# A change to a kernel

A Trainium2 kernel in raw Bass. Each change is traced through the code before it is run; then its result is given, and at the end why.

## The inputs

From the reference program:

~~~python
D_MODEL = 1024
BATCH = 1
SEQ = 512
DEPTH = 2
PLE_DIM = 256
A_HEADS = 8
A_HEAD_DIM = 64
IDX_HEADS = 4
IDX_DIM = 64
TOPK_MAX = 256
B_HEADS = 8
B_NOPE = 64
B_ROPE = 32
B_V = 64
Q_LORA = 384
KV_LORA = 256
C_CH = 512
CONV_W = 31
N_BRANCH = 3
BRANCH_W = 512
FF = (8 * D_MODEL + 3 * 256 - 1) // (3 * 256) * 256
ROPE_THETA = 10000.0
Q_BLOCK = 128
LN_EPS = 1e-5
RMS_EPS = 1e-6
ALPHA = (2 * DEPTH) ** 0.25
OUT_SCALE = (8 * DEPTH) ** -0.25
IN_SIZES = (A_HEADS * A_HEAD_DIM, A_HEAD_DIM, A_HEAD_DIM,
            IDX_HEADS * IDX_DIM, IDX_DIM, IDX_HEADS,
            Q_LORA, KV_LORA, B_ROPE,
            2 * C_CH,
            N_BRANCH * D_MODEL)
IN_SPLITS = tuple(int(v) for v in np.cumsum(IN_SIZES)[:-1])
N_IN = int(sum(IN_SIZES))
kernel_name = "hybrid_dsa_mla_conformer_deepnorm"
_drawn_inputs = setup_inputs
def setup_inputs(seed: int = 0) -> dict:
    key = jax.random.key(seed)
    ks = jax.random.split(key, 24)
    f32 = jnp.float32
    nrm = lambda k, shp, sc: jax.random.normal(k, shp, f32) * sc
    L, D = DEPTH, D_MODEL
    offset = jax.random.randint(ks[2], (BATCH, 1), 0, SEQ, dtype=jnp.int32)
    return {
        "x": nrm(ks[0], (BATCH, SEQ, D), 1.0),
        "p": nrm(ks[1], (DEPTH, BATCH, SEQ, PLE_DIM), 1.0),
        "positions": offset + jnp.arange(SEQ, dtype=jnp.int32)[None, :],
        "w_in": nrm(ks[3], (L, D, N_IN), D ** -0.5),
        "b_gate": nrm(ks[4], (L, N_BRANCH, D), 0.02),
        "q_norm_g": 1.0 + nrm(ks[5], (L, Q_LORA), 0.02),
        "w_uq": nrm(ks[6], (L, Q_LORA, B_HEADS * (B_NOPE + B_ROPE)), Q_LORA ** -0.5),
        "kv_norm_g": 1.0 + nrm(ks[7], (L, KV_LORA), 0.02),
        "w_ukv": nrm(ks[8], (L, KV_LORA, B_HEADS * (B_NOPE + B_V)), KV_LORA ** -0.5),
        "conv_w": nrm(ks[9], (L, CONV_W, C_CH), CONV_W ** -0.5),
        "conv_b": nrm(ks[10], (L, C_CH), 0.02),
        "conv_ln_g": 1.0 + nrm(ks[11], (L, C_CH), 0.02),
        "conv_ln_b": nrm(ks[12], (L, C_CH), 0.02),
        "w_branch": nrm(ks[13], (L, N_BRANCH, BRANCH_W, D), BRANCH_W ** -0.5 * OUT_SCALE),
        "w_out": nrm(ks[14], (L, D, D), D ** -0.5 * OUT_SCALE),
        "ln1_g": 1.0 + nrm(ks[15], (L, D), 0.02),
        "ln1_b": nrm(ks[16], (L, D), 0.02),
        "w_ffn_in": nrm(ks[17], (L, D, 2 * FF), D ** -0.5),
        "w_ffn_out": nrm(ks[18], (L, FF, D), FF ** -0.5 * OUT_SCALE),
        "w_ple_gate": nrm(ks[19], (L, D, D), D ** -0.5),
        "w_ple_proj": nrm(ks[20], (L, PLE_DIM, D), PLE_DIM ** -0.5 * OUT_SCALE),
        "ln2_g": 1.0 + nrm(ks[21], (L, D), 0.02),
        "ln2_b": nrm(ks[22], (L, D), 0.02),
    }
def setup_inputs(seed=0):
    import zlib
    import numpy as np
    out = dict(_drawn_inputs(seed))
    spreads = {}
    factors = {'b_gate': 8.0,
     'q_norm_g': 8.0,
     'w_uq': 3.286,
     'kv_norm_g': 8.0,
     'conv_b': 8.0,
     'conv_ln_g': 8.0,
     'conv_ln_b': 8.0}
    for name, (base, spread) in spreads.items():
        noise = np.random.default_rng([zlib.crc32(name.encode()), seed]).standard_normal(out[name].shape)
        drawn = base * np.exp(spread * noise) if base else spread * noise
        out[name] = __import__('jax').numpy.asarray(drawn.astype(out[name].dtype))
    for name, factor in factors.items():
        out[name] = (out[name] * factor).astype(out[name].dtype)
    return out
~~~

## The kernel

This version passes the check below. Parts that the changes do not touch are left out, as marked.

~~~python
from contextlib import ExitStack
import numpy as np
import concourse.bass as bass
from concourse import mybir
ALU = mybir.AluOpType
ACT = mybir.ActivationFunctionType
F32 = mybir.dt.float32
F32R = mybir.dt.float32r
I32 = mybir.dt.int32
P = 128
D = 1024
S = 512
L = 2
NT = S // P
DK = D // P
PLE = 256
AH, AD = 8, 64
IH, ID = 4, 64
TOPK = min(256, S // 4)
BH, BN, BR, BV = 8, 64, 32, 64
BQ = BN + BR
QL, KVL = 384, 256
CC, CW = 512, 31
CK = CC // P
FF = (8 * D + 3 * 256 - 1) // (3 * 256) * 256
FK = FF // P
# ... lines 27 to 37 left out
C_CKV = C_CQ + QL
C_KR = C_CKV + KVL
# ... lines 40 to 45 left out
TOKEN_GROUPS = [("idx", 452, 2, 4), ("cq", 416, 2, 4), ("ckv", 256, 4, 2), ("qa", 512, 2, 4)]
TOKEN_GROUPS += [("uq", 192, 3, 1)] * 4 + [("ukv", 512, 2, 1)] * 2
G_KI, G_KA, G_VA, G_WI = 256, 320, 384, 448
T_CONV = 14
T_U = T_CONV + 4
T_GATE = T_U + 6 + 4
GATES = 3 * DK
T_BR = T_GATE + GATES
T_OUT = T_BR + 12
T_PP = T_OUT + DK
# ... lines 56 to 63 stand in the diff
WS = 4
STAT = (0, 6)
FIRST = 452
EARLY = 2
START = 1
# ... lines 69 to 75 left out
UNITS = 2 * AH * NT
# ... lines 77 to 85 left out
SELECT_ROUNDS, SELECT_FRONT = TOPK // 8, 12
SELECT = [(k, part, qt) for k in range(SELECT_ROUNDS) for part in range(2) for qt in range(NT - 1, 0, -1)]
SELECT_LATE = SELECT[6 * SELECT_FRONT:]
# ... lines 89 to 99 left out
    steps = [("rope", 0), ("prep", ("B", 0))]
# ... lines 101 to 136 left out
BANKED = list(BANK_AT)
# ... lines 138 to 143 left out
def ready_at(unit):
    half = UNITS // 2
# ... lines 146 to 150 left out
for _q, _after in enumerate(([("tile", T_CONV + 2)], [("first half", T_CONV + 3)], [("tile", T_CONV + 3)])):
    FRONT += [("scratch", SCRATCH_T + IH * _q + _h) for _h in range(IH)] + _after
FRONT += [("tile", t) for t in range(T_U, T_GATE)]
CONV_PLACE = {}
# ... lines 155 to 161 stand in the diff
VS_PG = VS_LN1 + V_LN1
VS_FI = VS_PG + 2 * V_PG
VS_LN2 = VS_FI + FK // 2 * V_FI
V_LAYER = VS_LN2 + V_LN2
class Steps:
    def __init__(self, engine, semaphore):
        self.engine, self.semaphore, self.base, self.n = engine, semaphore, 0, 0
    def stage(self, base):
        self.base, self.n = base, 0
    def done(self, instruction):
        instruction.then_inc(self.semaphore, 1)
        self.n += 1
    def wait(self, back=0):
        self.engine.wait_ge(self.semaphore, self.base + (self.n - back))
    def end(self, name, n):
        assert self.n == n, f"{name} has {self.n} steps"
def build(nc, x_t, ple_t, pos, freq, weights, params, out):
    with ExitStack() as ctx:
# ... lines 180 to 182 left out
        def sem(name):
            return ctx.enter_context(nc.semaphore(name))
        xh = sb("xh", 0, [P, DK, S], F32R)
        xl = sb("xl", 16384, [P, DK, S], F32R)
        wraw = sb("wraw", 32768, [P, 2, TILE])
        wh = sb("wh", 40960, [P, WS, TILE], F32R)
        wl = sb("wl", 57344, [P, WS, TILE], F32R)
        ident = sb("ident", 73728, [P, P])
        ones_d = sb("ones_d", 74240, [P, P])
# ... lines 192 to 241 left out
        hh = sb("hh", A0 + 0, [P, FK, S], F32R)
        hl = sb("hl", A0 + 45056, [P, FK, S], F32R)
# ... lines 244 to 248 left out
        sums = [sb("sums0", A0 + 34368, [P, 2, S]), sb("sums1", A0 + 106496, [P, 2, S])]
        sq = [sb("sq0", A0 + 54848, [P, 2, S]), sb("sq1", A0 + 110592, [P, 2, S])]
        ones_1 = sb("ones_1", A0 + 127520, [P, P])
# ... lines 252 to 256 left out
        eps_ln = small[:, 24:25]
        warm = small[:, 25:26]
        mean4, var4, scale4 = small[:, 48:52], small[:, 52:56], small[:, 56:60]
# ... lines 260 to 264 left out
        psum = ctx.enter_context(nc.psum_tensor("banks", [P, 8, 512], F32))
        raw_loaded = [sem("raw_loaded0"), sem("raw_loaded1")]
        hi_ready, lo_ready, tile_used = sem("hi_ready"), sem("lo_ready"), sem("tile_used")
# ... lines 268 to 272 left out
        par_loaded, ple_loaded, out_stored = sem("par_loaded"), sem("ple_loaded"), sem("out_stored")
# ... lines 274 to 284 left out
        conv_done, stat_ready, centered_c, squared_c, sd_c, z_conv, th_ready, y2_ready = (
            sem("conv_done"), sem("stat_ready"), sem("centered_c"), sem("squared_c"), sem("sd_c"), sem("z_conv"),
            sem("th_ready"), sem("y2_ready"))
        y_high, y_low, branch_out, merged, merged_high, merged_low = (
            sem("y_high"), sem("y_low"), sem("branch_out"), sem("merged"), sem("merged_high"), sem("merged_low"))
        u_ready, shift_sum, shift_ready, shifted, squared, sum_ready, sq_summed = (
            sem("u_ready"), sem("shift_sum"), sem("shift_ready"), sem("shifted"), sem("squared"), sem("sum_ready"),
            sem("sq_summed"))
# ... lines 293 to 298 stand in the diff
            sem("p_high"), sem("p_low"), sem("pp_out"), sem("ple_th"), sem("h_done"), sem("ffn_th"), sem("ffn_s"),
            sem("ffn_high"))
        vec = sem("vec")
        passed = sem("passed")
        def width(qt):
# ... lines 304 to 309 stand in the diff
            return hconv[:, j, CW - 1:CW - 1 + S]
        def column(name, j):
            return par[:, PAR[name] + j:PAR[name] + j + 1]
        block = ctx.enter_context(nc.Block())
        @block.sync
        def _(sp):
            for t in range(2):
                sp.dma_start(wraw[:, t, :], weights[t]).then_inc(raw_loaded[t], 16)
                for j in range(2 * t, DK if t else 2):
                    sp.dma_start(u[:, j], x_t[:, j]).then_inc(x_loaded[j], 16)
            sp.wait_ge(first_low, 1)
            def load(t, tile):
                sp.wait_ge(lo_ready, tile - 1)
                sp.dma_start(wraw[:, t, :], weights[bass.ds(tile, 1)].rearrange("a p n -> (a p) n")).then_inc(
                    raw_loaded[t], 16)
# ... lines 325 to 334 stand in the diff
            nc.gpsimd.memset(causal[:], 0.0).then_inc(zeroed, 1)
            nc.gpsimd.memset(ones_d[:], 1.0 / D).then_inc(consts_ready, 1)
            nc.gpsimd.memset(ones_c[:], 1.0 / CC).then_inc(consts_ready, 1)
            nc.gpsimd.memset(ones_1[:], 1.0).then_inc(consts_ready, 1)
            nc.gpsimd.memset(eps_ln, LN_EPS).then_inc(consts_ready, 1)
# ... lines 340 to 363 left out
        for g, (name, ncol, nk, tiles) in enumerate(TOKEN_GROUPS):
# ... lines 365 to 372 left out
        def _(act):
# ... lines 374 to 388 left out
            def attention(layer, first):
                units, turns = layer * UNITS, layer * TURNS
                def arrived(kind, n, part=""):
                    act.wait_ge(turned, turns + (TURN_AT[(kind, n, part)] + 1))
# ... lines 393 to 428 left out
                for kind, n in STEPS:
# ... lines 430 to 448 left out
                    elif kind == "slot" and n in Y_SPLIT:
                        c = Y_SPLIT[n]
                        if c == 0:
# ... lines 452 to 475 stand in the diff
            act.wait_ge(raw_loaded[0], 16)
            nc.scalar.activation(wh[:, 0, 0:FIRST], wraw[:, 0, 0:FIRST], ACT.Copy).then_inc(first_high, 1)
            input_high(0)
            nc.scalar.activation(wh[:, 0, FIRST:TILE], wraw[:, 0, FIRST:TILE], ACT.Copy).then_inc(hi_ready, 1)
# ... lines 480 to 490 left out
            for layer in range(L):
                first = layer * TILES
                for kind, n in FRONT:
                    if kind == "first half":
                        continue
                    if kind == "tile":
# ... lines 497 to 503 stand in the diff
                                ple_loaded, 16)
                        if n in tile_group:
                            g, k = tile_group[n]
                            name, ncol, _, tiles = TOKEN_GROUPS[g]
                            if k == tiles - 1:
                                act.wait_ge(tile_used, first + (n + 1 + START))
# ... lines 510 to 601 left out
                for k in range(DK):
# ... lines 603 to 605 left out
                    elif k == 0:
                        act.wait_ge(h_done, layer * (DK + FK) + 2)
                    gate(T_PG + k, first, 2 + k // 2 * 2 % 6 + k % 2, th[:, k % 2, :], 0.0, ple_th)
                with act.Fori(0, FK // 2) as i:
                    for c in range(2):
                        high(T_FI + 2 * c + LEAD, first + i * 4)
                        act.wait_ge(h_done, layer * (DK + FK) + i * 2 + (DK + c + 1))
                        gate(T_FI + 2 * c, first + i * 4, 4 + 2 * c, th[:, c, :], 0.0, ffn_th)
                        high(T_FI + 2 * c + 1 + LEAD, first + i * 4)
# ... lines 615 to 638 stand in the diff
                nc.tensor.matmul(out, wh_, xh_, start=start, stop=False)
                nc.tensor.matmul(out, wh_, xl_, start=False, stop=False)
                return nc.tensor.matmul(out, wl_, xh_, start=False, stop=stop)
            def arrived(t, first):
                pe.wait_ge(lo_ready, first + (t + 1))
            def project(t, first, src_h, src_l, nk, outs, ready=None, ks=None):
# ... lines 645 to 648 left out
                lw = wl[:, t % WS, 0:nk * n].rearrange("p (k n) -> p k n", k=nk)
                for c, bank in enumerate(outs):
                    for k in ks:
                        if ready is not None and c == 0:
                            ready(k)
                        last = three(psum[:, bank, :], h[:, k, c * P:c * P + P], lw[:, k, c * P:c * P + P],
# ... lines 655 to 657 left out
            def group(t, layer, first):
                g, part = tile_group[t]
                name, ncol, nk, tiles = TOKEN_GROUPS[g]
                if part == 0:
                    if g >= 2:
                        pe.wait_ge(group_out, layer * 40 + 4 * (g - 1))
                    if g == 4:
                        pe.wait_ge(scratch_act, layer * SCRATCH + SCRATCH)
# ... lines 666 to 672 stand in the diff
                src_h, src_l, k0 = (xh, xl, 0) if g < 4 else (ch, cl, 0 if name == "uq" else 3)
                h = wh[:, t % WS, 0:nk * ncol].rearrange("p (k n) -> p k n", k=nk)
                lw = wl[:, t % WS, 0:nk * ncol].rearrange("p (k n) -> p k n", k=nk)
# ... lines 676 to 683 stand in the diff
                        th_, tl_ = src_h[:, k0 + k, b * P:b * P + P], src_l[:, k0 + k, b * P:b * P + P]
                        nc.tensor.matmul(o, th_, h[:, kk], start=(k == 0), stop=False)
# ... lines 686 to 691 stand in the diff
                if 4 <= n - 4 < SCRATCH_T:
                    pe.wait_ge(c_low, layer * 5 + (n - 7))
# ... lines 694 to 717 left out
            def attention(layer, first):
# ... lines 719 to 779 left out
                for kind, n in STEPS:
# ... lines 781 to 802 left out
                    elif kind == "value":
                        value(n)
# ... lines 805 to 838 stand in the diff
                    arrived(T_PP + q, first)
                    if q == 0:
# ... lines 841 to 844 left out
                lw = wl[:, q % WS, 0:4 * P].rearrange("p (k n) -> p k n", k=2)
                for k in range(2):
                    last = three(psum[:, 4 + 2 * (q % 2) + c, :], h[:, k, c * P:c * P + P], lw[:, k, c * P:c * P + P],
# ... lines 848 to 851 left out
            pe.sem_inc(tile_used, START)
            pe.wait_ge(consts_ready, 8)
            for _ in range(14):
                nc.tensor.matmul(psum[:, 7, 0:P], ones_c[:], ident[:], start=True, stop=True)
            pe.sem_inc(passed, 1)
            for layer in range(L):
                first = layer * TILES
# ... lines 859 to 864 stand in the diff
                        j, value = CONV_PLACE[n]
                        if n == T_CONV:
# ... lines 867 to 871 left out
                        half = {"first half": range(DK // 2), "tile": range(DK // 2 if n == T_CONV + 3 else 0, DK)}[kind]
# ... lines 873 to 881 left out
                for q in range(12):
# ... lines 883 to 899 left out
                    src_l = yl[2][:, :, CW - 1:CW - 1 + S] if br == 2 else yl[br]
# ... lines 901 to 903 left out
                def side_by_side(t, bank, src_h, src_l, ready):
                    for c in range(2):
                        arrived(t + c, first)
                    for kk in range(DK):
                        ready(kk)
                        cols = slice(kk * P, kk * P + P)
                        for c in range(2):
                            last = three(psum[:, bank + c, :], wh[:, (t + c) % WS, cols], wl[:, (t + c) % WS, cols],
                                         src_h[:, kk], src_l[:, kk], kk == 0, kk == DK - 1)
                            if kk == DK - 1:
                                last.then_inc(tile_used, 1)
# ... lines 915 to 924 stand in the diff
                norm(layer, 0, lambda: embedding(0, 0, layer, first), lambda: embedding(0, 1, layer, first))
                for q in range(1, 4):
# ... lines 927 to 933 stand in the diff
                    if k == 6:
                        pe.wait_ge(ple_th, layer * DK + (2 + 2))
                    side_by_side(T_PG + k, 2 + k % 6, xh, xl, x_block if k == 0 else lambda kk: None)
                pe.wait_ge(ple_th, layer * DK + (6 + 2))
                pe.sem_inc(passed, 1)
                with pe.Fori(0, FK // 2) as i:
                    for c in range(2):
# ... lines 941 to 954 stand in the diff
            steps = Steps(dve, vec)
            def rope(x, heads, half, c0, dst, done, count):
                x1, x2 = x[:, :, :, 0:half], x[:, :, :, half:2 * half]
                c = cos[:, :, c0:c0 + half].unsqueeze(2).to_broadcast([P, NT, heads, half])
# ... lines 959 to 1025 left out
            def attention(layer, last_conv_input):
# ... lines 1027 to 1088 left out
                for slot in range(UNITS + NORM_LAG):
# ... lines 1090 to 1105 left out
                    if slot == KEEP_SLOT:
                        steps.wait()
                        steps.done(v.tensor_scalar(keep_bias[:], work[:], -2e38, NEG, ALU.is_gt, ALU.mult))
                    if slot == KA_SLOT:
                        dve.wait_ge(ka_high, layer + 1)
                        v.tensor_tensor(ka_l[:], ka_t[:], ka_h[:].bitcast(F32), ALU.subtract).then_inc(ka_ready, 1)
                    if slot in Y_SPLIT:
                        c = Y_SPLIT[slot]
# ... lines 1114 to 1122 stand in the diff
                    v.tensor_tensor(u[:, j], u[:, j], psum[:, 2 + j % 2, :], ALU.add).then_inc(u_ready, 1)
# ... lines 1124 to 1130 stand in the diff
                steps.wait()
                for j in range(4):
                    arrive(j)
                    start(2 * j + 2)
                    start(2 * j + 3)
                    steps.wait()
# ... lines 1137 to 1141 left out
                for j in range(DK):
                    ins = v.scalar_tensor_tensor(u[:, j], psum[:, 0, :], -2.0, u[:, j], ALU.mult, ALU.add)
                    if j < 4:
                        ins.then_inc(shifted, 1)
# ... lines 1146 to 1148 left out
                steps.done(v.tensor_tensor(total, u[:, 0], u[:, 1], ALU.add))
                steps.wait()
# ... lines 1151 to 1157 stand in the diff
                    if j < DK - 1:
                        steps.done(ins)
                        steps.wait()
                    else:
# ... lines 1162 to 1188 stand in the diff
                            steps.wait(back=min(EARLY - 1, DK - 1 - j))
                        v.scalar_tensor_tensor(u[:, j], u[:, j], column(g, j), scale, ALU.mult,
# ... lines 1191 to 1198 stand in the diff
            for layer in range(L):
                first = layer * TILES
# ... lines 1201 to 1362 left out
                with dve.Fori(0, FK // 2) as i:
                    steps.stage(layer * V_LAYER + i * V_FI + VS_FI)
                    for c in range(2):
# ... lines 1366 to 1368 left out
                        steps.wait()
                        dve.wait_ge(tile_used, first + i * 4 + (T_FI + 2 * c + 2 + START))
                        v.tensor_tensor(tc, tc, psum[:, 5 + 2 * c, :], ALU.mult).then_inc(ffn_s, 1)
                        dve.wait_ge(ffn_high, layer * FK + i * 2 + (c + 1))
                        hhj, hlj = [a[:, bass.ds(i * 2 + c, 1), :].rearrange("p a n -> p (a n)") for a in (hh, hl)]
                        v.scalar_tensor_tensor(hlj, tc, 0.5, hhj.bitcast(F32), ALU.mult,
# ... lines 1375 to 1381 stand in the diff
def token_tiles(w, ncol, nk):
    k = w.shape[0] // P
    a = w.reshape(k // nk, nk, P, ncol).transpose(0, 2, 1, 3).reshape(k // nk, P, nk * ncol)
# ... lines 1385 to 1388 left out
def weight_tiles(w_in, w_uq, w_ukv, w_branch, w_out, w_ffn_in, w_ffn_out, w_ple_gate, w_ple_proj):
# ... lines 1390 to 1393 left out
    tiles = [token_tiles(idx, 452, 2), token_tiles(cq, 416, 2), token_tiles(cols(C_CKV, C_KR), 256, 4),
# ... lines 1395 to 1406 left out
    tiles.append(feature_tiles(w_out, P))
    tiles.append(padded(feature_tiles(w_ple_proj, 2 * P)))
    tiles.append(feature_tiles(w_ple_gate, P))
# ... lines 1410 to 1420 stand in the diff
           w_branch, w_out, ln1_g, ln1_b, w_ffn_in, w_ffn_out, w_ple_gate, w_ple_proj, ln2_g, ln2_b):
    import concourse.bacc as bacc
# ... lines 1423 to 1429 left out
    tiles = np.concatenate([weight_tiles(*[w[i] for w in ws]) for i in range(L)], axis=0)
# ... lines 1431 to 1448 left out
    args = [nc.dram_tensor(n, a.shape, mybir.dt.from_np(a.dtype), kind="ExternalInput").ap()
            for n, a in arrays.items()]
    args.append(nc.dram_tensor("out", _OUT, F32, kind="ExternalOutput").ap())
# ... lines 1452 to 1455 left out
~~~

## The check

Each version is built for the chip and then run in the instruction-level simulator with its race detector on. The run must end, and the outputs must be finite and agree with the reference within bounds. A version can fail by a data race, a semaphore race, a deadlock, NaN or inf, wrong values, a read of memory that it has not written, or a refusal by the build. The simulator fills memory that was never written with NaN and refuses most reads of bytes that still belong to an earlier tile.

## Change 1, to the kernel above

~~~diff
--- before.py
+++ after.py
@@ -56,8 +56,18 @@
 T_PG = T_PP + 4
 T_FI = T_PG + DK
 T_FO = T_FI + 2 * FK
-PARTS = -(-FK // DK)
-TILES = T_FO + PARTS * DK
+HALVES = 2
+HALF = S // HALVES
+WHOLE = DK - 2
+DOWN = [(j, k, None) for j in range(WHOLE) for k in range(FK)]
+DOWN += [(j, k, half) for half in range(HALVES) for j in range(WHOLE, DK) for k in range(FK)]
+DOWN_TILES = -(-len(DOWN) // DK)
+DOWN_AT = {(j, half): n for n, (j, k, half) in enumerate(DOWN) if k == FK - 1}
+SQUARES_AT = {11: (0, 1, 2, 3), 14: (4,), 17: (5,)}
+HALF_SQUARES_AT = {20: ((6, 0),), 22: ((7, 0),), 27: ((6, 1),)}
+SUMS_AT, SPREAD_AT = DOWN_AT[(DK - 1, 0)] + 10, DOWN_AT[(DK - 1, 0)] + 22
+OTHER_AT = 5
+TILES = T_FO + DOWN_TILES
 assert TILES % 4 == 0
 TILE = 1024
 LEAD = 3
@@ -155,7 +165,7 @@
 for _j in range(CK):
     for _v in range(2):
         CONV_PLACE[(T_CONV if _j < 2 else T_U + 2) + 2 * _j + _v] = (_j, _v)
-V_FRONT, V_ATTN, V_CONV, V_LN1, V_LN2, V_PG, V_FI = 133 - len(SELECT_LATE), 121 + UNITS + len(SELECT_LATE), 5, 37, 21, 8, 2
+V_FRONT, V_ATTN, V_CONV, V_LN1, V_LN2, V_PG, V_FI = 133 - len(SELECT_LATE), 121 + UNITS + len(SELECT_LATE), 5, 37, 33, 8, 2
 VS_ATTN = V_FRONT
 VS_CONV = VS_ATTN + V_ATTN
 VS_LN1 = VS_CONV + V_CONV
@@ -293,6 +303,7 @@
         mean_ready, sq_ready, var_ready, warmed, sd_ready, diag_ready, spread, mean_spread = (
             sem("mean_ready"), sem("sq_ready"), sem("var_ready"), sem("warmed"), sem("sd_ready"), sem("diag_ready"),
             sem("spread"), sem("mean_spread"))
+        u_half, sq_half, sq_half_summed = sem("u_half"), sem("sq_half"), sem("sq_half_summed")
         z_ready, x_high, x_ready, z_full = (
             sem("z_ready"), sem("x_high"), sem("x_ready"), sem("z_full"))
         p_high, p_low, pp_out, ple_th, h_done, ffn_th, ffn_s, ffn_high = (
@@ -304,6 +315,12 @@
             return (qt + 1) * P
         def wide(qt):
             return sum(width(q) for q in range(1, qt))
+        def split_at(layer, n, half=0):
+            return layer * 3 * DK + DK * (n + half)
+        def stat(layer, n, half=0):
+            return layer * (1 + HALVES) + n + half
+        def columns_of(half):
+            return slice(HALF * half, HALF * half + HALF)
         def gate_at(g, j):
             return (ga, gb)[g][:, j] if g < 2 else gc[j // 4][:, j % 4]
         def conv(j):
@@ -325,10 +342,11 @@
             with sp.Fori(1, L * TILES // 2) as m:
                 for t in range(2):
                     load(t, m * 2 + t)
-            for j in range(DK):
-                sp.wait_ge(z_full, j + 1)
-                sp.dma_start(out[:, j], u[:, j]).then_inc(out_stored, 16)
-            sp.wait_ge(out_stored, 16 * DK)
+            for half in range(HALVES):
+                for j in range(DK):
+                    sp.wait_ge(z_full, DK * half + j + 1)
+                    sp.dma_start(out[:, j, columns_of(half)], u[:, j, columns_of(half)]).then_inc(out_stored, 16)
+            sp.wait_ge(out_stored, 16 * DK * HALVES)
         @block.gpsimd
         def _(pool):
             nc.gpsimd.memset(ident[:], 0.0).then_inc(zeroed, 1)
@@ -452,24 +470,35 @@
                             act.wait_ge(turn_out, turns + (TURN_AT[("prep", ("A", 3), "")] + 1))
                         nc.scalar.activation(yh[1][:, c], yb[:, c], ACT.Copy).then_inc(y_high, 1)
             def squares(layer, n, j):
-                x0 = layer * 16 + 8 * n
+                x0 = layer * (DK + WHOLE) + DK * n
                 if j < 4:
                     act.wait_ge(shifted, layer * 8 + (4 * n + j + 1))
                 else:
                     act.wait_ge(u_ready, x0 + (j + 1 + 2))
                 if j >= 3:
-                    act.wait_ge(sq_summed, layer * 14 + (7 * n + j - 2))
+                    act.wait_ge(sq_summed, layer * (DK - 1 + WHOLE - 1) + ((DK - 1) * n + j - 2))
                 dst = sums[n][:, 1] if j == 0 else sq[n][:, j % 2]
                 nc.scalar.activation(dst, u[:, j], ACT.Square).then_inc(squared, 1)
-            def deviation(layer, n):
-                act.wait_ge(warmed, layer * 2 + (n + 1 + START))
+            def squares_of_half(layer, j, half):
+                act.wait_ge(u_half, layer * 2 * HALVES + (2 * half + j - WHOLE + 1))
+                act.wait_ge(sq_summed, layer * (DK - 1 + WHOLE - 1) + (DK - 1 + j - 2))
+                nc.scalar.activation(sq[1][:, j % 2, columns_of(half)], u[:, j, columns_of(half)],
+                                     ACT.Square).then_inc(sq_half, 1)
+            def deviation(layer, n, half=None):
+                at = stat(layer, n, half or 0)
+                var = var4 if half is None else var4[:, 2 * half:2 * half + 2]
+                act.wait_ge(warmed, at + (1 + START))
                 nc.scalar.activation(warm, eps_ln, ACT.Sqrt).then_inc(warmed, 1)
-                act.wait_ge(var_ready, layer * 2 + (n + 1))
-                nc.scalar.activation(var4, var4, ACT.Sqrt, bias=eps_ln).then_inc(sd_ready, 1)
-            def norm_high(layer, n, j):
-                act.wait_ge(z_ready, layer * 16 + (8 * n + j + 1))
-                nc.scalar.activation(xh[:, j], u[:, j], ACT.Identity,
-                                     bias=column(("l1b", "l2b")[n], j)).then_inc(x_high, 1)
+                act.wait_ge(var_ready, at + 1)
+                nc.scalar.activation(var, var, ACT.Sqrt, bias=eps_ln).then_inc(sd_ready, 1)
+            def norm_high(layer, n, j, half=None):
+                act.wait_ge(z_ready, split_at(layer, n, half or 0) + (j + 1))
+                c = slice(0, S) if half is None else columns_of(half)
+                bias = column(("l1b", "l2b")[n], j)
+                if n == 1 and layer == L - 1:
+                    nc.scalar.activation(u[:, j, c], u[:, j, c], ACT.Identity, bias=bias).then_inc(z_full, 1)
+                else:
+                    nc.scalar.activation(xh[:, j, c], u[:, j, c], ACT.Identity, bias=bias).then_inc(x_high, 1)
             def input_high(j):
                 act.wait_ge(x_loaded[j], 16)
                 nc.scalar.activation(xh[:, j], u[:, j], ACT.Copy).then_inc(x_high, 1)
@@ -497,7 +526,7 @@
                         if layer == 0 or n > 0:
                             high(n + LEAD, first)
                         if n == 1:
-                            act.wait_ge(x_ready, layer * 16 + DK)
+                            act.wait_ge(x_ready, split_at(layer, 0) + DK)
                             act.dma_start(par[:], params[layer]).then_inc(
                                 par_loaded, 16)
                             act.dma_start(praw[:], ple_t[layer]).then_inc(
@@ -615,24 +644,24 @@
                         act.wait_ge(ffn_s, layer * FK + i * 2 + (c + 1 + 2))
                         nc.scalar.activation(hh[:, bass.ds(i * 2 + c, 1), :].rearrange("p a n -> p (a n)"),
                                              th[:, c, :], ACT.Copy, scale=0.5).then_inc(ffn_high, 1)
-                for k in range(PARTS * DK):
+                for k in range(DOWN_TILES):
                     if T_FO + k + LEAD < TILES or layer < L - 1:
                         high(T_FO + k + LEAD, first)
-                    j = k // PARTS
-                    if k % PARTS == 0 and j >= 4:
-                        for jj in range(4) if j == 4 else range(j - 1, j):
-                            squares(layer, 1, jj)
-                squares(layer, 1, DK - 1)
-                deviation(layer, 1)
+                    for jj in SQUARES_AT.get(k, ()):
+                        squares(layer, 1, jj)
+                    for j, half in HALF_SQUARES_AT.get(k, ()):
+                        squares_of_half(layer, j, half)
+                    if k == DOWN_TILES - 5:
+                        deviation(layer, 1, 0)
+                    if k >= DOWN_TILES - 4:
+                        for j in range(2 * (k - DOWN_TILES + 4), 2 * (k - DOWN_TILES + 4) + 2):
+                            norm_high(layer, 1, j, 0)
+                squares_of_half(layer, DK - 1, 1)
+                deviation(layer, 1, 1)
                 if layer < L - 1:
                     high(LEAD, first + TILES)
-                    for j in range(DK):
-                        norm_high(layer, 1, j)
-                else:
-                    for j in range(DK):
-                        act.wait_ge(z_ready, layer * 16 + (DK + j + 1))
-                        nc.scalar.activation(u[:, j], u[:, j], ACT.Identity,
-                                             bias=column("l2b", j)).then_inc(z_full, 1)
+                for j in range(DK):
+                    norm_high(layer, 1, j, 1)
         @block.tensor
         def _(pe):
             def three(out, wh_, wl_, xh_, xl_, start, stop):
@@ -666,7 +695,7 @@
                         pe.wait_ge(c_low, layer * 5 + 5)
                     if g == 5:
                         pe.wait_ge(conv_in, layer * CK + 2)
-                if layer == 0 and t == 0:
+                if t == 0:
                     pe.wait_ge(first_low, 1)
                 else:
                     arrived(t, first)
@@ -676,8 +705,8 @@
                 for kk in range(nk):
                     k = nk * part + kk
                     if g == 0:
-                        pe.wait_ge(x_ready, layer * 16 + (k + 1))
-                        if layer == 0 and k == 1:
+                        pe.wait_ge(x_ready, k + 1)
+                        if k == 1:
                             arrived(t, first)
                     for b in range(NT):
                         o = psum[:, 4 * (g % 2) + b, 0:ncol]
@@ -686,6 +715,29 @@
                         nc.tensor.matmul(o, th_, lw[:, kk], start=False, stop=False)
                         last = nc.tensor.matmul(o, tl_, h[:, kk], start=False, stop=(k == nk * tiles - 1))
                 last.then_inc(tile_used, 1)
+            def index_by_halves(layer, first):
+                name, ncol, nk, tiles = TOKEN_GROUPS[0]
+                for half in range(HALVES):
+                    for t in range(tiles):
+                        if half == 0:
+                            arrived(t, first)
+                        h = wh[:, t % WS, 0:nk * ncol].rearrange("p (k n) -> p k n", k=nk)
+                        lw = wl[:, t % WS, 0:nk * ncol].rearrange("p (k n) -> p k n", k=nk)
+                        for kk in range(nk):
+                            k = nk * t + kk
+                            pe.wait_ge(x_ready, split_at(layer - 1, 1, half) + (DK + k + 1))
+                            for b in range(2 * half, 2 * half + 2):
+                                o = psum[:, b, 0:ncol]
+                                th_, tl_ = xh[:, k, b * P:b * P + P], xl[:, k, b * P:b * P + P]
+                                nc.tensor.matmul(o, th_, h[:, kk], start=(k == 0), stop=False)
+                                nc.tensor.matmul(o, th_, lw[:, kk], start=False, stop=False)
+                                last = nc.tensor.matmul(o, tl_, h[:, kk], start=False, stop=(k == nk * tiles - 1))
+                        if half == 1:
+                            last.then_inc(tile_used, 1)
+                        elif t == 0:
+                            half_sums(layer - 1, 1)
+                        elif t == 1:
+                            half_spread(layer - 1, 1)
             def scratch(n, layer):
                 if n >= 4:
                     pe.wait_ge(scratch_act, layer * SCRATCH + (n - 3))
@@ -805,34 +857,63 @@
                     elif kind == "out":
                         pe.wait_ge(value_out, units + (8 * n + 8))
                         turn_blocks("out", n, "", [ystage[:, n % 2, b, :] for b in range(NT)], P)
-            def down(t, part, first, bank, start, stop):
-                arrived(t, first)
-                blocks = min(DK, FK - part * DK)
-                for b in range(blocks):
-                    k, c = part * DK + b, slice(b * P, b * P + P)
-                    last = three(psum[:, bank, :], wh[:, t % WS, c], wl[:, t % WS, c], hh[:, k], hl[:, k],
-                                 start and b == 0, stop and b == blocks - 1)
-                last.then_inc(tile_used, 1)
+            def by_token(bank, block, blocks):
+                for i, b in enumerate(blocks):
+                    last = nc.tensor.matmul(bank[:, i:i + 1], block[:, b * P:b * P + P], ones_d[:, 0:1], start=True,
+                                            stop=True)
+                return last
+            def half_sums(layer, half):
+                at, c, blocks = stat(layer, 1, half), columns_of(half), range(2 * half, 2 * half + 2)
+                by_mean, by_square = [psum[:, 2 + 2 * half + i, 0:2] for i in range(2)]
+                pe.wait_ge(sum_ready, at + 1)
+                by_token(by_mean, sums[1][:, 0], blocks).then_inc(mean_ready, 1)
+                pe.wait_ge(sq_half_summed, layer * 2 * HALVES + (2 * half + 2))
+                by_token(by_square, sums[1][:, 1], blocks).then_inc(sq_ready, 1)
+                nc.tensor.matmul(psum[:, STAT[1], c], ones_d[:], sums[1][:, 0, c], start=True,
+                                 stop=True).then_inc(mean_spread, 1)
+            def half_spread(layer, half):
+                c = columns_of(half)
+                pe.wait_ge(diag_ready, stat(layer, 1, half) + 1)
+                nc.tensor.matmul(psum[:, STAT[1] + 1, c], ones_1[:], sums[1][:, 1, c], start=True,
+                                 stop=True).then_inc(spread, 1)
+            def down(layer, first):
+                x0 = layer * (DK + WHOLE) + DK
+                for n, (j, k, half) in enumerate(DOWN):
+                    t, c = T_FO + n // DK, slice(n % DK * P, n % DK * P + P)
+                    if n % DK == 0:
+                        arrived(t, first)
+                    if k == 0:
+                        if half != 1:
+                            pe.wait_ge(u_ready, x0 + (j + 1))
+                    if j == 0 and k % DK == 0:
+                        pe.wait_ge(h_done, layer * (DK + FK) + (DK + min(k + DK, FK) + 2))
+                    if half is None:
+                        bank, src_h, src_l = psum[:, 2 + j % 2, :], hh[:, k], hl[:, k]
+                    else:
+                        bank = psum[:, 2 + 2 * half + j % 2, 0:HALF]
+                        src_h, src_l = hh[:, k, columns_of(half)], hl[:, k, columns_of(half)]
+                    last = three(bank, wh[:, t % WS, c], wl[:, t % WS, c], src_h, src_l, k == 0, k == FK - 1)
+                    if n % DK == DK - 1 or n == len(DOWN) - 1:
+                        last.then_inc(tile_used, 1)
+                    if n == DOWN_AT[(3, None)]:
+                        shift(layer, 1)
+                    if n == SUMS_AT:
+                        half_sums(layer, 0)
+                    if n == SPREAD_AT:
+                        half_spread(layer, 0)
             def shift(layer, n):
                 pe.wait_ge(shift_sum, layer * 2 + (n + 1))
                 nc.tensor.matmul(psum[:, 0, :], ones_c[:], sums[n][:, 0], start=True, stop=True).then_inc(shift_ready, 1)
-            def norm(layer, n, before=None, between=None):
+            def norm(layer, n, before, between):
                 mean, scale, by_mean, by_square = [psum[:, b, :] for b in (STAT[n], STAT[n] + 1, STAT[n] + 1, 2)]
-                def by_token(bank, block):
-                    for b in range(NT):
-                        last = nc.tensor.matmul(bank[:, b:b + 1], block[:, b * P:b * P + P], ones_d[:, 0:1], start=True,
-                                                stop=True)
-                    return last
-                if before is not None:
-                    before()
-                pe.wait_ge(sum_ready, layer * 2 + (n + 1))
-                by_token(by_mean, sums[n][:, 0]).then_inc(mean_ready, 1)
-                pe.wait_ge(sq_summed, layer * 14 + 7 * (n + 1))
-                by_token(by_square, sums[n][:, 1]).then_inc(sq_ready, 1)
+                before()
+                pe.wait_ge(sum_ready, stat(layer, n) + 1)
+                by_token(by_mean, sums[n][:, 0], range(NT)).then_inc(mean_ready, 1)
+                pe.wait_ge(sq_summed, layer * (DK - 1 + WHOLE - 1) + (DK - 1) * (n + 1))
+                by_token(by_square, sums[n][:, 1], range(NT)).then_inc(sq_ready, 1)
                 nc.tensor.matmul(mean, ones_d[:], sums[n][:, 0], start=True, stop=True).then_inc(mean_spread, 1)
-                if between is not None:
-                    between()
-                pe.wait_ge(diag_ready, layer * 2 + (n + 1))
+                between()
+                pe.wait_ge(diag_ready, stat(layer, n) + 1)
                 nc.tensor.matmul(scale, ones_1[:], sums[n][:, 1], start=True, stop=True).then_inc(spread, 1)
             def embedding(q, c, layer, first):
                 if c == 0:
@@ -859,6 +940,9 @@
                 for kind, n in FRONT:
                     if kind == "scratch":
                         scratch(n, layer)
+                    elif layer > 0 and n < TOKEN_GROUPS[0][3]:
+                        if n == 0:
+                            index_by_halves(layer, first)
                     elif n in tile_group:
                         group(n, layer, first)
                     else:
@@ -915,10 +999,10 @@
                 for k in range(DK):
                     if k < 2:
                         if k == 0:
-                            pe.wait_ge(u_ready, layer * 16 + 2)
+                            pe.wait_ge(u_ready, layer * (DK + WHOLE) + 2)
                             side_by_side(T_OUT, 2, mh, ml, merged_block)
                         continue
-                    pe.wait_ge(u_ready, layer * 16 + (k + 1))
+                    pe.wait_ge(u_ready, layer * (DK + WHOLE) + (k + 1))
                     project(T_OUT + k, first, mh, ml, DK, [2 + k % 2])
                     if k == 3:
                         shift(layer, 0)
@@ -927,7 +1011,7 @@
                     for c in range(2):
                         embedding(q, c, layer, first)
                 def x_block(kk):
-                    pe.wait_ge(x_ready, layer * 16 + (DK + kk + 1))
+                    pe.wait_ge(x_ready, split_at(layer, 0) + (DK + kk + 1))
                 for k in range(0, DK, 2):
                     if k == 2:
                         pe.wait_ge(pp_out, layer * DK + DK)
@@ -941,14 +1025,10 @@
                         pe.wait_ge(ffn_s, layer * FK + i * 2 + (c + 1))
                         project(T_FI + 2 * c, first + i * 4, xh, xl, DK, [4 + 2 * c])
                         project(T_FI + 2 * c + 1, first + i * 4, xh, xl, DK, [5 + 2 * c])
-                for j in range(DK):
-                    pe.wait_ge(u_ready, layer * 16 + (DK + j + 1))
-                    for part in range(PARTS):
-                        pe.wait_ge(h_done, layer * (DK + FK) + (DK + min(DK * (part + 1), FK) + 2))
-                        down(T_FO + PARTS * j + part, part, first, 2 + j % 2, part == 0, part == PARTS - 1)
-                    if j == 3:
-                        shift(layer, 1)
-                norm(layer, 1)
+                down(layer, first)
+                if layer == L - 1:
+                    half_sums(layer, 1)
+                    half_spread(layer, 1)
         @block.vector
         def _(dve):
             v = nc.vector
@@ -1114,9 +1194,82 @@
                         dve.wait_ge(y_high, layer * 12 + (c + 1))
                         v.tensor_tensor(yl[1][:, c], yb[:, c], yh[1][:, c].bitcast(F32), ALU.subtract).then_inc(y_low, 1)
                 steps.end("V_ATTN", V_ATTN)
+            def norm_by_halves(layer, add_square):
+                total, squares = sums[1][:, 0], sums[1][:, 1]
+                x0, summed = layer * 2 * HALVES, layer * (DK - 1 + WHOLE - 1) + DK - 1
+                def arrive(j, half):
+                    c = columns_of(half)
+                    dve.wait_ge(tile_used, first + (T_FO + DOWN_AT[(j, half)] // DK + 1 + START))
+                    v.tensor_tensor(u[:, j, c], u[:, j, c], psum[:, 2 + 2 * half + j % 2, 0:HALF],
+                                    ALU.add).then_inc(u_half, 1)
+                    dve.wait_ge(u_half, x0 + (2 * half + j - WHOLE + 1))
+                    ins = v.tensor_tensor(total[:, c], total[:, c], u[:, j, c], ALU.add)
+                    if j < DK - 1:
+                        steps.done(ins)
+                        steps.wait()
+                    else:
+                        ins.then_inc(sum_ready, 1)
+                def add_square_of(j, half):
+                    c, at = columns_of(half), 2 * half + j - WHOLE
+                    dve.wait_ge(sq_half, x0 + (at + 1))
+                    if at == 0:
+                        dve.wait_ge(sq_summed, summed + (WHOLE - 1))
+                    else:
+                        dve.wait_ge(sq_half_summed, x0 + at)
+                    v.tensor_tensor(squares[:, c], squares[:, c], sq[1][:, j % 2, c], ALU.add).then_inc(
+                        sq_half_summed, 1)
+                def chain(half, other):
+                    at, c, pair = stat(layer, 1, half), columns_of(half), slice(2 * half, 2 * half + 2)
+                    by_mean, by_square = [psum[:, 2 + 2 * half + i, 0:2] for i in range(2)]
+                    mean, scale = psum[:, STAT[1], c], psum[:, STAT[1] + 1, c]
+                    z0 = split_at(layer, 1, half)
+                    def center(j):
+                        steps.done(v.tensor_tensor(u[:, j, c], u[:, j, c], mean, ALU.subtract))
+                    dve.wait_ge(mean_ready, at + 1)
+                    steps.done(v.tensor_copy(mean4[:, pair], by_mean))
+                    steps.wait()
+                    steps.done(v.tensor_tensor(scale4[:, pair], mean4[:, pair], mean4[:, pair], ALU.mult))
+                    steps.wait()
+                    dve.wait_ge(sq_ready, at + 1)
+                    v.tensor_tensor(var4[:, pair], by_square, scale4[:, pair], ALU.subtract).then_inc(var_ready, 1)
+                    dve.wait_ge(mean_spread, at + 1)
+                    for j in range(EARLY):
+                        center(j)
+                    dve.wait_ge(sd_ready, at + 1)
+                    steps.done(v.reciprocal(scale4[:, pair], var4[:, pair]))
+                    steps.wait()
+                    v.tensor_tensor(squares[:, c].rearrange("p (t x) -> p t x", t=2),
+                                    ident[:].unsqueeze(1).to_broadcast([P, 2, P]),
+                                    scale4[:, pair].unsqueeze(2).to_broadcast([P, 2, P]), ALU.mult).then_inc(diag_ready, 1)
+                    dve.wait_ge(spread, at + 1)
+                    for j in range(DK + 1):
+                        if j < DK:
+                            if j >= EARLY:
+                                steps.wait(back=min(EARLY - 1, DK - 1 - j))
+                            v.scalar_tensor_tensor(u[:, j, c], u[:, j, c], column("l2g", j), scale, ALU.mult,
+                                                   ALU.mult).then_inc(z_ready, 1)
+                            if j + EARLY < DK:
+                                center(j + EARLY)
+                        if j >= 1 and layer < L - 1:
+                            dve.wait_ge(x_high, z0 + (DK + j))
+                            v.scalar_tensor_tensor(xl[:, j - 1, c], u[:, j - 1, c], column("l2b", j - 1),
+                                                   xh[:, j - 1, c].bitcast(F32), ALU.add, ALU.subtract).then_inc(x_ready, 1)
+                        if j == OTHER_AT:
+                            steps.wait()
+                            other()
+                add_square(WHOLE - 1)
+                for j in range(WHOLE, DK):
+                    arrive(j, 0)
+                for j in range(WHOLE, DK):
+                    add_square_of(j, 0)
+                chain(0, lambda: arrive(WHOLE, 1))
+                arrive(DK - 1, 1)
+                for j in range(WHOLE, DK):
+                    add_square_of(j, 1)
+                chain(1, lambda: None)
             def norm(layer, n, start, tile):
-                x0, g, b = layer * 16 + 8 * n, ("l1g", "l2g")[n], ("l1b", "l2b")[n]
-                last = n == 1 and layer == L - 1
+                x0, g, b = layer * (DK + WHOLE) + DK * n, ("l1g", "l2g")[n], ("l1b", "l2b")[n]
+                summed = layer * (DK - 1 + WHOLE - 1) + (DK - 1) * n
                 total, squares = sums[n][:, 0], sums[n][:, 1]
                 def arrive(j):
                     dve.wait_ge(tile_used, first + (tile(j) + 1 + START))
@@ -1124,7 +1277,7 @@
                 def add_square(j):
                     dve.wait_ge(squared, x0 + (j + 1))
                     if j > 1:
-                        dve.wait_ge(sq_summed, layer * 14 + (7 * n + j - 1))
+                        dve.wait_ge(sq_summed, summed + (j - 1))
                     v.tensor_tensor(squares, squares, sq[n][:, j % 2], ALU.add).then_inc(sq_summed, 1)
                 start(0)
                 start(1)
@@ -1151,7 +1304,7 @@
                 for j in (2, 3):
                     steps.done(v.tensor_tensor(total, total, u[:, j], ALU.add))
                     steps.wait()
-                for j in range(4, DK):
+                for j in range(4, (DK, WHOLE)[n]):
                     arrive(j)
                     dve.wait_ge(u_ready, x0 + (j + 1 + 2))
                     ins = v.tensor_tensor(total, total, u[:, j], ALU.add)
@@ -1162,27 +1315,30 @@
                         ins.then_inc(sum_ready, 1)
                     for k in {4: (1, 2, 3), 5: (4,), 6: (5, 6), 7: (7,)}[j]:
                         add_square(k)
+                if n == 1:
+                    norm_by_halves(layer, add_square)
+                    return
                 mean, scale, by_mean, by_square = [psum[:, b, :] for b in (STAT[n], STAT[n] + 1, STAT[n] + 1, 2)]
                 def center(j):
                     steps.done(v.tensor_tensor(u[:, j], u[:, j], mean, ALU.subtract))
-                dve.wait_ge(mean_ready, layer * 2 + (n + 1))
+                dve.wait_ge(mean_ready, stat(layer, n) + 1)
                 steps.done(v.tensor_copy(mean4, by_mean[:, 0:NT]))
                 steps.wait()
                 steps.done(v.tensor_tensor(scale4, mean4, mean4, ALU.mult))
                 steps.wait()
-                dve.wait_ge(sq_ready, layer * 2 + (n + 1))
+                dve.wait_ge(sq_ready, stat(layer, n) + 1)
                 v.tensor_tensor(var4, by_square[:, 0:NT], scale4, ALU.subtract).then_inc(var_ready, 1)
-                dve.wait_ge(sd_ready, layer * 2 + (n + 1))
+                dve.wait_ge(sd_ready, stat(layer, n) + 1)
                 steps.done(v.reciprocal(scale4, var4))
                 steps.wait()
                 v.tensor_tensor(squares.rearrange("p (t x) -> p t x", t=NT),
                                 ident[:].unsqueeze(1).to_broadcast([P, NT, P]),
                                 scale4.unsqueeze(2).to_broadcast([P, NT, P]), ALU.mult).then_inc(diag_ready, 1)
-                dve.wait_ge(mean_spread, layer * 2 + (n + 1))
+                dve.wait_ge(mean_spread, stat(layer, n) + 1)
                 for j in range(EARLY):
                     center(j)
                 steps.wait()
-                dve.wait_ge(spread, layer * 2 + (n + 1))
+                dve.wait_ge(spread, stat(layer, n) + 1)
                 for j in range(DK + 1):
                     if j < DK:
                         if j >= EARLY:
@@ -1191,8 +1347,8 @@
                                                ALU.mult).then_inc(z_ready, 1)
                         if j + EARLY < DK:
                             center(j + EARLY)
-                    if 1 <= j <= DK and not last:
-                        dve.wait_ge(x_high, x0 + (DK + j))
+                    if 1 <= j <= DK:
+                        dve.wait_ge(x_high, split_at(layer, n) + (DK + j))
                         v.scalar_tensor_tensor(xl[:, j - 1], u[:, j - 1], column(b, j - 1), xh[:, j - 1].bitcast(F32),
                                                ALU.add, ALU.subtract).then_inc(x_ready, 1)
             dve.sem_inc(passed, 1)
@@ -1375,7 +1531,7 @@
                                                ALU.subtract).then_inc(h_done, 1)
                 steps.end("V_FI", V_FI)
                 steps.stage(layer * V_LAYER + VS_LN2)
-                norm(layer, 1, lambda j: None, lambda j: T_FO + PARTS * j + PARTS - 1)
+                norm(layer, 1, lambda j: None, lambda j: T_FO + DOWN_AT[(j, None)] // DK)
                 steps.end("V_LN2", V_LN2)
 def padded(tiles):
     return np.concatenate([tiles, np.zeros(tiles.shape[:2] + (TILE - tiles.shape[2],), tiles.dtype)], axis=2)
@@ -1410,11 +1566,10 @@
     fi = feature_tiles(w_ffn_in, P)
     for j in range(FK):
         tiles += [fi[j:j + 1], fi[FK + j:FK + j + 1]]
-    down = w_ffn_out.reshape(FK, P, DK, P).transpose(2, 1, 0, 3)
-    for j in range(DK):
-        for part in range(PARTS):
-            blocks = down[j, :, part * DK:part * DK + DK]
-            tiles.append(padded(blocks.reshape(1, P, -1)))
+    down = w_ffn_out.reshape(FK, P, DK, P).transpose(2, 0, 1, 3)
+    blocks = [down[j, k] for j, k, _ in DOWN]
+    blocks += [np.zeros_like(blocks[0])] * (DK * DOWN_TILES - len(blocks))
+    tiles.append(np.stack(blocks).reshape(DOWN_TILES, DK, P, P).transpose(0, 2, 1, 3).reshape(DOWN_TILES, P, DK * P))
     return np.concatenate(tiles, axis=0)
 _OUT = (P, DK, S)
 def kernel(x, p, positions, w_in, b_gate, q_norm_g, w_uq, kv_norm_g, w_ukv, conv_w, conv_b, conv_ln_g, conv_ln_b,
~~~

### Trace

1. Inventory of the diff, in order.
 - Constants: `DOWN`, `DOWN_TILES`, `DOWN_AT`, ACT placement tables, `TILES`; `V_LN2` 21 to 33.
 - New semaphores `u_half`, `sq_half`, `sq_half_summed`; helpers `split_at`, `stat`, `columns_of`.
 - SP: `out` stored by halves on `z_full`.
 - ACT: `squares`, `squares_of_half`, `deviation`, `norm_high`; par wait on `x_ready`; the down loop.
 - PE: `group` takes the index tiles for layer 0 only, `index_by_halves` (banks 0-3), `half_sums` (2/3 or 4/5, and 6), `half_spread` (7), `down`, `norm`, FRONT dispatch, rebased waits.
 - DVE: `norm_by_halves`, bounds in `norm`, tile lambda. Host: down weights repacked.

2. Numbers. FF = 2816, FK = 22, DK = 8, WHOLE = 6. `len(DOWN)` = 132 + 88 = 220, so `DOWN_TILES` = 28 instead of 24, and TILES stays a multiple of 4. `DOWN_AT`: j0 21, j1 43, j2 65, j3 87, j4 109, j5 131, (6,0) 153, (7,0) 175, (6,1) 197, (7,1) 219. `SUMS_AT` = 185, `SPREAD_AT` = 197. The host appends 4 zero blocks, giving 224 = 28·8. Axes `[j,k,p,c]` stack to `[28,8,P,P]` and transpose to `[28,P,1024]`, matching slice `n % DK * P`. The last tile's `tile_used` comes from `n == len(DOWN) - 1`.

3. Does `V_LN2` = 33 fit? The old 21 was 1 + 2 + 3 (j 4-6) + 3 + 8 = 17 printed, so the omitted shift part holds 4. The new count is 4 + 1 + 2 + 2 (j 4,5) = 9; `arrive(6,0)` 1; first `chain` 3 + 8; `arrive(6,1)` 1; second chain 11. The sum is 33, as asserted.

4. Counter bases. `u_ready` and `squared` gain 8 + 6 = 14 per layer; users say `layer * (DK + WHOLE)`. `sq_summed` gains 7 + 5 = 12. `z_ready` gains 24 per layer, and `x_high` and `x_ready` gain 24 in layer 0, the latter two after 8 inputs. Layer 0 norm 1 half 0 waits x_ready 8+8+k+1, half 1 16+8+k+1; the par wait in layer 1 is 32 = 8+24. `stat` gives 3 per layer to `sum_ready`, `mean_ready`, `sq_ready`, `mean_spread`, `warmed`, `var_ready`, `sd_ready`, `diag_ready`, `spread`. `z_full` reaches 16 in the last layer, and SP waits 1 to 16. All agree.

5. Can ACT and PE lock in the first part of down? `high(T_FO+k+3)` needs down tile k-1 used (inferred from WS = 4; its body is left out). At k=11 `squares` for j=3 needs `add_square(1)`, which follows `arrive(4)`, tile 109//8 = 13. Hi of tile 14 is already issued, so PE reaches 13. `shift` at n=87 follows tile 10's increment, since 87 % 8 = 7; DVE's `arrive(3)` uses tile 10. k=14 needs arrival 4 (tile 13), k=17 arrival 5 (tile 16). Each is reachable.

6. The halves. k=20: tile 19 is used, `arrive(6,0)` gives u_half 1. k=22: tile 21, u_half 2. The sq slots are free: j=6 waits for square 4, j=7 for square 5. `half_sums(0)` at n=185 needs `sum_ready` and sq_half_summed 2, both fed by k≤22. ACT k=23 does `deviation`; DVE makes the diagonal; PE at n=197 lies in tile 24, whose hi was k=21. At k=24 ACT needs tile 23 (n=191), before PE's block at 197.

7. Continue to the end: does the DVE wait `x_high, z0 + (DK + j)` cross with ACT? j=2 needs norm_high(1), k=24. j=3 needs norm_high(2), k=25, behind tile 24 used (n=199). j=5 needs norm_high(4), k=26, behind tile 25, free for PE. Then `other()` runs `arrive(6,1)`, tile 24. ACT k=27 first squares (6,1), whose u_half 3 is now given, then norm_high(6),(7). DVE's j=6 needs only norm_high(5). No cycle.

8. Boundary of layers. After the loop ACT squares (7,1), which needs `arrive(7,1)` on tile 27, and enters `deviation(layer,1,1)`. PE serves it from `index_by_halves`: t=0 needs x_ready 17 and 18, then `half_sums(0,1)`; t=1, then `half_spread(0,1)`. Tiles 0-2 had their hi at k=25..27; tile 3 follows the deviation. ACT reaches `high(4)` only after all eight half-1 `norm_high`, so waiting on `tile_used` of tile 0, signalled in half 1, cannot block its own producers. In the last layer the two helpers follow `down` directly.

9. PSUM drains of the down sums. Bank 2 for (6,0) waits u_ready x0+7, arrivals 0-4; bank 3 waits x0+8, arrivals 0-5. The half-1 group skips the wait but uses banks 4 and 5, last read in the FFN; the j=0 waits on `h_done` up to DK+22+2 cover that. `half_sums(0)` reuses 2 and 3 after `sum_ready`, whose chain passed both u_half increments. Its `start=True` hits banks 2, 3 and 6 while the accumulation is open in 4; the Trainium skill's PSUM page limits the clearing to the written bank and quadrants. `half_sums(1)` likewise follows arrivals from 4 and 5.

10. Does PE write bank 6 or 7 for half 1 while DVE reads half 0's columns? That would collide although columns differ. Bank 6: the last `center(7)` is issued at j=5 and `steps.wait()` precedes `other()`, hence before half 1's `sum_ready`. Bank 7: PE waits for half 1's `diag_ready`, which needs `sd_ready` from ACT, and ACT earlier waited for z_ready of j=7 half 0 in `norm_high`. That holds in the last layer too, where no `x_high` wait exists.

11. Index banks in layer 1: 0 and 1 for half 0 (bank 0's shift was read before `shifted`); 2 and 3 for half 1, whose means were read before z. The next group, banks 4-7, starts after x_ready 32, so DVE has left 6 and 7. The par overwrite waits for 32 too.

12. Same-engine reads in `chain`. Centers 0 and 1 are covered by the `steps.wait()` after `reciprocal`. At j=2 back=1 covers center(2); at j=7 back is 0, with everything complete since j=5. `scale4`, `mean4`, `var4` pairs are separate columns. `squares[:, c]` becomes the diagonal only after `sq_ready` and `sd_ready`. In `arrive(7,1)` the preceding total add was waited for.

13. `sums1` and `sq1` start at A0+106496, above `hl`'s end at A0+90112. New operands are slices of existing tensors, each VectorE instruction has at most one PSUM input, and PE widths stay within a bank. The semaphore total cannot be formed; three were added.

14. Weighing: no fault was found. The riskiest access is PE's half-1 write of bank 7 beside half-0 reads; it is closed by `act.wait_ge(z_ready, ...)` ahead of `sd_ready`, then `diag_ready`. Left-out users of the rebased counters are the remaining risk. The forecast is a pass.

Verdict before the run: it passes the check (chance of passing: 87 in 100).

### Result

The version passed the check. It also gave the right result on a Trainium2 chip.

## Why change 1 passed

A near version failed with a data race:

~~~text
PsumBankConflict: PSUM bank conflict (core 0): PE WRITE(banks) and the earlier DVE READ(banks) both use PSUM bank 2, partitions 0-31, and nothing orders them: the earlier instruction is DVE instruction #877 and engine PE is only synchronized with DVE instructions through #876.
Prior Instruction I-12838 : DVE TensorCopy wait:S[mean_ready]>=2 out=[dt.float32@sb_small_62_set+48:[[256, 128], [1, 2]]] in=[dt.float32@banks_set+1024:[[4096, 128], [1, 2]]]  update:S[vec]++1
[cut]
~~~

From that version to this one:

~~~diff
--- before.py
+++ after.py
@@ -65,4 +65,5 @@
 DOWN_AT = {(j, half): n for n, (j, k, half) in enumerate(DOWN) if k == FK - 1}
 SQUARES_AT = {11: (0, 1, 2, 3), 14: (4,), 17: (5,)}
+HALF_SQUARES_AT = {20: ((6, 0),), 22: ((7, 0),), 27: ((6, 1),)}
 SUMS_AT, SPREAD_AT = DOWN_AT[(DK - 1, 0)] + 10, DOWN_AT[(DK - 1, 0)] + 22
 OTHER_AT = 5
@@ -649,8 +650,6 @@
                     for jj in SQUARES_AT.get(k, ()):
                         squares(layer, 1, jj)
-                    for half in range(HALVES):
-                        for j in range(WHOLE, DK):
-                            if k == -(-(DOWN_AT[(j, half)] + 1) // DK):
-                                squares_of_half(layer, j, half)
+                    for j, half in HALF_SQUARES_AT.get(k, ()):
+                        squares_of_half(layer, j, half)
                     if k == DOWN_TILES - 5:
                         deviation(layer, 1, 0)
@@ -866,5 +865,5 @@
             def half_sums(layer, half):
                 at, c, blocks = stat(layer, 1, half), columns_of(half), range(2 * half, 2 * half + 2)
-                by_mean, by_square = [psum[:, 2 + 2 * half, 2 * i:2 * i + 2] for i in range(2)]
+                by_mean, by_square = [psum[:, 2 + 2 * half + i, 0:2] for i in range(2)]
                 pe.wait_ge(sum_ready, at + 1)
                 by_token(by_mean, sums[1][:, 0], blocks).then_inc(mean_ready, 1)
@@ -1222,5 +1221,5 @@
                 def chain(half, other):
                     at, c, pair = stat(layer, 1, half), columns_of(half), slice(2 * half, 2 * half + 2)
-                    by_mean, by_square = [psum[:, 2 + 2 * half, 2 * i:2 * i + 2] for i in range(2)]
+                    by_mean, by_square = [psum[:, 2 + 2 * half + i, 0:2] for i in range(2)]
                     mean, scale = psum[:, STAT[1], c], psum[:, STAT[1] + 1, c]
                     z0 = split_at(layer, 1, half)
~~~

The tightest place is `half_sums`. PE signals `mean_ready` after the `by_mean` matmuls, then waits only for `sq_half_summed` before it writes `by_square`. DVE meanwhile runs `steps.done(v.tensor_copy(mean4[:, pair], by_mean))`, and PE waits for nothing that follows that read. The kernel holds because `psum[:, 2 + 2 * half + i, 0:2]` puts the two results in different banks: 2 and 3 for half 0, 4 and 5 for half 1.

The near version used `psum[:, 2 + 2 * half, 2 * i:2 * i + 2]`, columns 0:2 and 2:4 of one bank. Its message shows the DVE copy waiting on `mean_ready` >= 2, which is `at + 1` with `at` = 1 (layer 0, half 0). It reads `banks_set+1024`, which is bank 2, into `small` at 48, which is `mean4`. PE was synchronized only through DVE #876, one instruction before that copy; #876 is likely the last `sq_half_summed` add. The PE write is likely `by_square`; the message does not print that instruction. The diff's other change, `HALF_SQUARES_AT`, is not what the message reports. The near version's expression placed `squares_of_half` for (6, 1) at k = 25, ahead of `norm_high(4)` at k = 26, which DVE in layer 0 awaits before it runs `arrive(6, 1)`; by the printed code that would have been a deadlock once the bank conflict was gone.

The rule is in the message and in the Trainium skill's PSUM page: two engines on one bank and quadrant collide even at disjoint columns, while different banks run clean. Later writes to banks 2 and 3 are `index_by_halves`' second half, behind `x_ready` values that follow both reads.

The trace in hindsight. The forecast was right, but the trace passed over the deciding pair. Steps 9 and 10 checked earlier users of banks 2 to 5 and the reuse of banks 6 and 7. They never tested the copy of `by_mean` against PE's following write of `by_square`, and step 14 named bank 7 as the riskiest access. Step 9 gives the two banks, "`half_sums(0)` reuses 2 and 3", without saying why two are needed.

Step 13 is false in "`sums1` and `sq1` start at A0+106496": `sq1` starts at A0+110592. Its conclusion stands, since both lie above A0+90112. Step 11 is inexact in "bank 0's shift was read before `shifted`": all eight `scalar_tensor_tensor` instructions read bank 0, and only those for j < 4 increment `shifted`. The order before `index_by_halves` writes bank 0 comes from its `x_ready` waits, which later DVE instructions satisfy. Step 5 rested on the left-out body of `high`, and step 3 inferred 4 left-out steps. The pass settles the `V_LN2` count of 33 and the doubt about left-out users of the rebased counters.

To carry over. When one engine signals a first PSUM result and goes on to write a second, check whether the reader of the first is ordered before that second write; if not, two results that share a quadrant need that order added or different banks, not just different columns.
